# A change to a kernel

A Trainium2 kernel in raw Bass. Each change is traced through the code before it is run; then its result is given, and at the end why.

## The inputs

From the reference program:

~~~python
D_MODEL = 1024
BATCH = 1
SEQ = 512
DEPTH = 2
N_MIXERS = 2
N_LAYERS_A = (DEPTH + 1) // 2
N_LAYERS_B = DEPTH // 2
A_CHUNK = 128
A_D_FFN = 4 * D_MODEL
A_WIDTH = A_D_FFN // 2
A_GROUPS = 8
A_GROUP_DIM = A_WIDTH // A_GROUPS
B_HEAD_DIM = 64
B_HEADS = D_MODEL // (2 * B_HEAD_DIM)
B_V_DIM = 2 * B_HEAD_DIM
Q_BLOCK = 128
REL_BUCKETS = 32
REL_MAX_DISTANCE = 128
FFN_DIM = ((8 * D_MODEL // 3 + 127) // 128) * 128
CONV_WIDTH = 3
DEEPNORM_ALPHA = (2 * DEPTH) ** 0.25
DEEPNORM_BETA = (8 * DEPTH) ** -0.25
LN_EPS = 1e-5
kernel_name = "hybrid_gmlp_diffattn_convffn_deepnorm"
_drawn_inputs = setup_inputs
def setup_inputs(seed: int = 0) -> dict:
    key = jax.random.key(seed)
    ks = jax.random.split(key, 20)
    nrm = jax.random.normal
    f32 = jnp.float32
    x = nrm(ks[0], (BATCH, SEQ, D_MODEL), f32)
    positions = jnp.broadcast_to(jnp.arange(SEQ, dtype=jnp.int32)[None], (BATCH, SEQ))
    rel_bias_table = 0.5 * nrm(ks[1], (REL_BUCKETS, B_HEADS), f32)
    a_w_in = nrm(ks[2], (N_LAYERS_A, D_MODEL, A_D_FFN), f32) * D_MODEL ** -0.5
    a_norm_g = 1.0 + 0.02 * nrm(ks[3], (N_LAYERS_A, A_WIDTH), f32)
    a_norm_b = 0.02 * nrm(ks[4], (N_LAYERS_A, A_WIDTH), f32)
    a_w_s = nrm(ks[5], (N_LAYERS_A, A_GROUPS, A_CHUNK, A_CHUNK), f32) * A_CHUNK ** -0.5
    a_b_s = 1.0 + 0.1 * nrm(ks[6], (N_LAYERS_A, A_GROUPS, A_CHUNK), f32)
    a_w_out = nrm(ks[7], (N_LAYERS_A, A_WIDTH, D_MODEL), f32) * (A_WIDTH ** -0.5 * DEEPNORM_BETA)
    b_w_qkv = nrm(ks[8], (N_LAYERS_B, D_MODEL, 3 * D_MODEL), f32) * D_MODEL ** -0.5
    b_lambda = 0.1 * nrm(ks[9], (N_LAYERS_B, 4, B_HEAD_DIM), f32)
    b_subln_g = 1.0 + 0.02 * nrm(ks[10], (N_LAYERS_B, B_V_DIM), f32)
    b_w_out = nrm(ks[11], (N_LAYERS_B, B_HEADS * B_V_DIM, D_MODEL), f32) * (D_MODEL ** -0.5 * DEEPNORM_BETA)
    f_w_in = nrm(ks[12], (DEPTH, D_MODEL, 2 * FFN_DIM), f32) * D_MODEL ** -0.5
    f_conv_w = nrm(ks[13], (DEPTH, CONV_WIDTH, FFN_DIM), f32) * CONV_WIDTH ** -0.5
    f_conv_b = 0.02 * nrm(ks[14], (DEPTH, FFN_DIM), f32)
    f_w_down = nrm(ks[15], (DEPTH, FFN_DIM, D_MODEL), f32) * (FFN_DIM ** -0.5 * DEEPNORM_BETA)
    ln_g = 1.0 + 0.02 * nrm(ks[16], (DEPTH, 2, D_MODEL), f32)
    ln_b = 0.02 * nrm(ks[17], (DEPTH, 2, D_MODEL), f32)
    return {"x": x, "positions": positions, "rel_bias_table": rel_bias_table,
            "a_w_in": a_w_in, "a_norm_g": a_norm_g, "a_norm_b": a_norm_b,
            "a_w_s": a_w_s, "a_b_s": a_b_s, "a_w_out": a_w_out,
            "b_w_qkv": b_w_qkv, "b_lambda": b_lambda, "b_subln_g": b_subln_g,
            "b_w_out": b_w_out, "f_w_in": f_w_in, "f_conv_w": f_conv_w,
            "f_conv_b": f_conv_b, "f_w_down": f_w_down, "ln_g": ln_g, "ln_b": ln_b}
def setup_inputs(seed=0):
    import zlib
    import numpy as np
    out = dict(_drawn_inputs(seed))
    spreads = {}
    factors = {'a_norm_g': 32.455,
     'a_norm_b': 32.93,
     'b_lambda': 8.0,
     'b_subln_g': 22.298,
     'f_conv_b': 8.0,
     'a_b_s': 3.555}
    for name, (base, spread) in spreads.items():
        noise = np.random.default_rng([zlib.crc32(name.encode()), seed]).standard_normal(out[name].shape)
        drawn = base * np.exp(spread * noise) if base else spread * noise
        out[name] = __import__('jax').numpy.asarray(drawn.astype(out[name].dtype))
    for name, factor in factors.items():
        out[name] = (out[name] * factor).astype(out[name].dtype)
    return out
~~~

## The kernel

This version passes the check below. Parts that the changes do not touch are left out, as marked.

~~~python
import math
from contextlib import ExitStack
import concourse.bass as bass
from concourse import mybir
P = 128
NB = 512
UC = 2048
F32 = mybir.dt.float32
F32R = mybir.dt.float32r
I32 = mybir.dt.int32
ALU = mybir.AluOpType
ACT = mybir.ActivationFunctionType
# ... lines 13 to 25 left out
def encoder_kernel(nc, x, positions, rel_bias_table, a_w_in, a_norm_g, a_norm_b, a_w_s, a_b_s,
                   a_w_out, b_w_qkv, b_lambda, b_subln_g, b_w_out, f_w_in, f_conv_w, f_conv_b,
                   f_w_down, ln_g, ln_b, bounds, out):
    S, D = x.shape[1], x.shape[2]
    TB = S // P
    KD = D // P
# ... lines 32 to 34 left out
    H = rel_bias_table.shape[1]
# ... lines 36 to 42 left out
    NCP = f_conv_w.shape[1] + 1
    SPAN = 2 * S
    U_AV = 0
    U_AU = U_AV + WIDTH * KD // UC
    U_AO = U_AU + WIDTH * KD // UC
    U_F = [U_AO + MA * D // UC, 0]
    U_D = [U_F[0] + 2 * FF * KD // UC, 0]
# ... lines 50 to 53 left out
    U_V67 = U_QK1 + H - 1
    U_BO = U_V67 + 1
    U_F[1] = U_BO + D * KD // UC
    U_D[1] = U_F[1] + 2 * FF * KD // UC
# ... lines 58 to 61 left out
    KB = 1024
# ... lines 63 to 66 left out
    xt_hi = at("xt_hi", 16 * KB, [P, KD, S], F32R)
    xt_lo = at("xt_lo", 32 * KB, [P, KD, S], F32R)
# ... lines 69 to 75 left out
    R_U = 120 * KB
# ... lines 77 to 98 left out
    o_rs = at("o_rs", R_U + 66 * KB, [P, S])
# ... lines 100 to 135 left out
    ones = tiny("ones", [P, P], F32R)
# ... lines 137 to 146 left out
    eps_col = tiny("eps_col", [P, 1])
# ... lines 148 to 166 left out
    with ExitStack() as ctx:
        bank = [ctx.enter_context(nc.psum_tensor(f"bank{b}", [P, NB], F32)) for b in range(8)]
# ... lines 169 to 183 left out
        lam_step, dist_step, flag_done, tab_done = sem("lam_step"), sem("dist_step"), sem("flag_done"), sem("tab_done")
        v_mm, v_act, v_stats, v_mean, v_var, v_rstd = (sem("v_mm"), sem("v_act"), sem("v_stats"), sem("v_mean"),
                                                       sem("v_var"), sem("v_rstd"))
        v_scaled, v_gain, v_ready, vs_hi_done, vs_lo_done = (sem("v_scaled"), sem("v_gain"), sem("v_ready"),
                                                             sem("vs_hi_done"), sem("vs_lo_done"))
        y_half = sem("y_half")
        u_mm, mix_mm, u_act, y_biased, y_done = sem("u_mm"), sem("mix_mm"), sem("u_act"), sem("y_biased"), sem("y_done")
        gate_mm, up_mm, tap_mid, tap_left, tap_right, gelu_done, act_done = (
            sem("gate_mm"), sem("up_mm"), sem("tap_mid"), sem("tap_left"), sem("tap_right"), sem("gelu_done"),
            sem("act_done"))
        bv_mm, bv_hi_done, bv_lo_done = sem("bv_mm"), sem("bv_hi_done"), sem("bv_lo_done")
        q_mm, k_mm, qk_hi_done, qk_lo_done = sem("q_mm"), sem("k_mm"), sem("qk_hi_done"), sem("qk_lo_done")
        sc_mm, sc_done, exp_done = sem("sc_mm"), sem("sc_done"), sem("exp_done")
        rs_done, c1_done, p0_done, mixp_done = sem("rs_done"), sem("c1_done"), sem("p0_done"), sem("mixp_done")
        at_mm, at_hi_done, at_lo_done = sem("at_mm"), sem("at_hi_done"), sem("at_lo_done")
        pv_mm, sq_hi_done, sq_lo_done, ms_mm, ln_done, rs_o_done, o_done = (
            sem("pv_mm"), sem("sq_hi_done"), sem("sq_lo_done"), sem("ms_mm"), sem("ln_done"), sem("rs_o_done"),
            sem("o_done"))
        by_dist_stored, bias_stored, general_stored = sem("by_dist_stored"), sem("bias_stored"), sem("general_stored")
        bias_landed = [sem(f"bias_landed{t}") for t in range(TB)]
        g_step, bias_made = sem("g_step"), sem("bias_made")
# ... lines 205 to 219 stand in the diff
        def hi_of(u):
            if u in (U_BO + 2, U_BO + 3):
                h = H // 2 * (u - U_BO - 2)
                return val_hi[:, h:h + H // 2, :, :].rearrange("p h t n -> p (h t n)")
            if u + 1 in AFTER_OUT or u == U_QK0:
                return x_hi[:, :]
            if u + 2 in AFTER_OUT:
                return y_hi[:, :]
            return w_hi[:, u % 2, :]
        def lo_of(u):
            if u in (U_BO + 2, U_BO + 3):
                h = H // 2 * (u - U_BO - 2)
                return val_lo[:, h:h + H // 2, :, :].rearrange("p h t n -> p (h t n)")
            if u + 1 in AFTER_OUT or u == U_QK0:
                return x_lo[:, :]
            if u + 2 in AFTER_OUT:
                return y_lo[:, :]
            return w_lo[:, u % 2, :]
        def rows_of(u0, j):
            if u0 + j == U_BO + 3:
# ... lines 240 to 254 left out
        def _(sp):
# ... lines 256 to 260 left out
            def cols(w, c, n, k0=0, nk=KD):
# ... lines 262 to 264 left out
            def load_ln(n):
                l, j = n // 2, n % 2
                sp.wait_ge(rows_ready, TB * n) if n else sp.wait_ge(y_done, MA)
                if n == 2:
                    sp.wait_ge(sc_done, 2 * TB * H)
# ... lines 270 to 282 left out
            def load_tokens_side(w, c0, u0, n, done=0):
                for g in range(done // 2, n // 2):
                    for j in range(2):
                        u = u0 + 2 * g + j
                        load_unit(u, cols(w, c0 + NB * g, NB, KD // 2 * j, KD // 2), dst=raw(u, NB))
# ... lines 288 to 322 left out
            def load_bias(h):
                for t in range(TB):
                    if h:
                        sp.wait_ge(sc_done, 2 * TB * (h - 1) + 2 * t + 2)
# ... lines 327 to 338 left out
            load_unit(U_V67, cols(b_w_qkv[0], 2 * D + NB + 2 * P, 2 * P), dst=raw(U_V67, 2 * P))
            load_bias(H - 1)
            load_rows_of(b_w_out[0], U_BO, U_F[1] - U_BO, 2)
# ... lines 342 to 352 left out
        def landed_count(u):
            same = [v for v in range(2 + u % 2, u + 1, 2)]
            return 16 * sum(2 if v == U_QK0 or U_QK1 <= v < U_V67 else 1 for v in same)
        @block.scalar
        def _(act_e):
            def weights(u, i=None, step=0, per=16):
                more = (lambda k: i * k) if step else (lambda k: 0)
                act_e.wait_ge(w_landed[u % 2], landed_count(u) + more(per * step // 2))
                if u in (U_BO + 2, U_BO + 3):
                    act_e.wait_ge(pv_mm, H // 2 * (u - U_BO - 1))
                elif u in (U_F[0] - 2, U_F[0] - 1):
                    act_e.wait_ge(bias_made, 1)
                elif u == U_QK0:
                    act_e.wait_ge(w_used, U_BV)
                elif u in AFTER_OUT or u - 1 in AFTER_OUT:
                    act_e.wait_ge(w_used, u - 3)
                elif u >= 2 and u + 1 not in AFTER_OUT and u + 2 not in AFTER_OUT:
                    act_e.wait_ge(w_used, u - 1 + more(step))
                act_e.copy(hi_of(u), w_raw[:, u % 2, :]).then_inc(w_hi_done, 1)
# ... lines 372 to 403 left out
            def piece(p):
                u, c, n = PIECES[p]
                act_e.wait_ge(w_piece[p], 16)
                ins = act_e.copy(w_hi[:, u, c * n:c * n + n], w_raw[:, u, c * n:c * n + n])
                ins.then_inc(w_hi_done if p in (3, 5) else piece_hi, 1)
# ... lines 409 to 412 left out
            for t in range(TB):
                piece(t)
                x_half(t, 0)
            x_half(0, 1)
            piece(4)
            piece(5)
# ... lines 419 to 466 left out
            def ffn(l):
                u0, f0 = U_F[l], FB * l
                def group(i=None, first=False, last=False):
# ... lines 470 to 476 left out
                    for j in range(2):
# ... lines 478 to 480 left out
                        act_e.activation(conv[:, j, :], bank[j][:, :], ACT.Identity,
                                         bias=conv_col(l, NCP - 1, off + j), scale=conv_col(l, 1, off + j)
# ... lines 483 to 514 left out
            def query_key(h, c):
                act_e.wait_ge(q_mm if c == 0 else k_mm, h + 1)
                if h >= 2 and c == 0:
                    act_e.wait_ge(sc_mm, 2 * TB * (h - 1))
                act_e.activation(qk_hi[:, h % 2, c, :], query_key_bank(c)[:, :], ACT.Copy,
                                 scale=HD ** -0.5 if c == 0 else 1.0).then_inc(qk_hi_done, 1)
            def exps(h, t):
                for j in range(2):
                    act_e.wait_ge(sc_done, 2 * TB * h + 2 * t + j + 1)
                    act_e.activation(prob[:, t, j, :], prob[:, t, j, :], ACT.Exp, bias=nmax[:, t, j:j + 1],
                                     scale=-1.0, accum_out=psums[:, t, j:j + 1]).then_inc(exp_done, 1)
            def probs_hi(h, k):
                act_e.wait_ge(at_mm, TB * h + k + 1)
                if k == 0 and h >= 1:
                    act_e.wait_ge(pv_mm, h)
                    if h < H - 1:
                        act_e.wait_ge(ms_mm, h)
                act_e.copy(at_hi[:, k, :], bank[5 + k % 2][:, :]).then_inc(at_hi_done, 1)
            def squares(h):
                act_e.wait_ge(pv_mm, h + 1)
                if h >= 1:
                    act_e.wait_ge(ms_mm, h)
                act_e.activation(o_sq[:, :], bank[7][:, :], ACT.Square)
# ... lines 538 to 549 stand in the diff
            for n in range(TB):
                values_hi(n)
            weights(U_V45)
            query_key(0, 0)
            query_key(0, 1)
            weights(U_QK1)
            values_hi(TB)
            exps(0, 0)
            exps(0, 1)
            values_hi(TB + 1)
            weights(U_QK1 + 1)
            exps(0, 2)
            exps(0, 3)
            query_key(1, 0)
            query_key(1, 1)
            for h in range(H - 2):
                probs_hi(h, 0)
                probs_hi(h, 1)
# ... lines 568 to 580 stand in the diff
            probs_hi(h, 1)
# ... lines 582 to 588 stand in the diff
            exps(h + 1, 2)
            exps(h + 1, 3)
            values_hi(TB + 3)
            weights(U_BO + 1)
            squares(h)
            h = H - 1
# ... lines 595 to 605 stand in the diff
            stationary(o_t, None, 3, o_done, H, to=rows_of(U_BO, 3)[0])
            weights(U_F[1])
            weights(U_F[1] + 1)
            enter(3, U_F[1])
            ffn(1)
            act_e.wait_ge(tail_ready, 2)
            act_e.dma_start(out[0].rearrange("(t p) d -> t p d", p=P)[TB - 1, :, NB:D - 2 * P],
                            x_tok[:, TB - 1, NB:D - 2 * P]
                            ).then_inc(out_stored, 16)
        @block.vector
        def _(dve):
            def weights(u, dyn=0):
                dve.wait_ge(w_hi_done, u + 1 + dyn)
                if u in (U_BO + 3, U_F[0] + 2, U_F[1], U_F[1] + 2):
                    dve.wait_ge(w_lo_done, u)
                dve.tensor_tensor(lo_of(u), w_raw[:, u % 2, :], hi_of(u), ALU.subtract).then_inc(w_lo_done, 1)
            def split_rows(e, t):
                dve.wait_ge(xt_hi_done, row_count(e, t))
                for h in range(2):
                    ins = dve.tensor_tensor(xt_lo[:, 4 * h:4 * h + 4, t * P:t * P + P],
                                            bank[2 * t + h][:, :].rearrange("p (k n) -> p k n", n=P),
                                            xt_hi[:, 4 * h:4 * h + 4, t * P:t * P + P], ALU.subtract)
                ins.then_inc(xt_lo_done, 1)
            def stationary(src, n, k, i=None, step=0, to=None):
                hi, lo = (s_hi[:, k % 2, :, :], s_lo[:, k % 2, :, :]) if to is None else to
                dyn = i * step if step else 0
                dve.wait_ge(s_hi_done, n + 1 + dyn)
                dve.tensor_tensor(lo, src[:, bass.ds(i * (2 * step) + 2 * k, 2), :] if step else
                                  src[:, 2 * k:2 * k + 2, :], hi, ALU.subtract).then_inc(s_lo_done, 1)
# ... lines 635 to 704 left out
            def piece(p):
                u, c, n = PIECES[p]
                if p in (3, 5):
                    dve.wait_ge(w_hi_done, u + 1)
                else:
                    dve.wait_ge(piece_hi, p + 1 if p < 3 else 4)
                part = slice(c * n, c * n + n)
                ins = dve.tensor_tensor(w_lo[:, u, part], w_raw[:, u, part], w_hi[:, u, part], ALU.subtract)
                ins.then_inc(w_lo_done if p in (3, 5) else piece_lo, 1)
# ... lines 714 to 718 left out
            for t in range(TB):
                piece(t)
                x_half(t, 0)
            x_half(0, 1)
            piece(4)
            piece(5)
# ... lines 725 to 799 left out
            def v_lo(m, i=None):
# ... lines 801 to 803 left out
                hi, lo = gate_rows(m)
                dve.tensor_tensor(lo.rearrange("p t n -> p (t n)"), blk, hi.rearrange("p t n -> p (t n)"),
# ... lines 806 to 862 left out
            S_D[1] = S_BO + U_F[1] - U_BO
# ... lines 864 to 899 left out
            def values_lo(n):
                dve.wait_ge(bv_hi_done, n + 1)
                if n < TB:
                    dve.tensor_tensor(val_lo[:, 0:H // 2, n, :], bank[n][:, :].rearrange("p (k n) -> p k n", n=P),
                                      val_hi[:, 0:H // 2, n, :], ALU.subtract).then_inc(bv_lo_done, 1)
                else:
                    h, t = H // 2 + (n - TB) // 2 * 2, (n - TB) % 2 * 2
                    dve.tensor_tensor(val_lo[:, h:h + 2, t:t + 2, :].rearrange("p h t n -> p t h n"),
                                      pair_bank(n)[:, :].rearrange("p (t h n) -> p t h n", t=2, n=P),
                                      val_hi[:, h:h + 2, t:t + 2, :].rearrange("p h t n -> p t h n"), ALU.subtract
                                      ).then_inc(bv_lo_done, 1)
            def query_key(h, c):
                dve.wait_ge(qk_hi_done, 2 * h + c + 1)
                hi, lo = qk_hi[:, h % 2, c, :], qk_lo[:, h % 2, c, :]
                if c == 0:
                    ins = dve.scalar_tensor_tensor(out=lo, in0=query_key_bank(0)[:, :], scalar=HD ** -0.5, in1=hi,
                                                   op0=ALU.mult, op1=ALU.subtract)
                else:
                    ins = dve.tensor_tensor(lo, query_key_bank(1)[:, :], hi, ALU.subtract)
                ins.then_inc(qk_lo_done, 1)
            def scored(h, t):
# ... lines 921 to 923 left out
                for j in range(2):
                    dve.wait_ge(sc_mm, 2 * TB * h + 2 * t + j + 1)
                    dve.tensor_tensor_reduce(prob[:, t, j, :], score_bank(h, t, j)[:, :], bias_sb[:, t, :], -1.0, 3.0e38,
                                             ALU.add, ALU.min, nmax[:, t, j:j + 1]).then_inc(sc_done, 1)
# ... lines 928 to 940 left out
            def probs_lo(h, k):
                dve.wait_ge(at_hi_done, TB * h + k + 1)
                dve.tensor_tensor(at_lo[:, k, :], bank[5 + k % 2][:, :], at_hi[:, k, :], ALU.subtract
                                  ).then_inc(at_lo_done, 1)
            def values(h):
                dve.wait_ge(rs_o_done, h + 1)
                dve.scalar_tensor_tensor(out=o_t[:, h, :], in0=bank[7][:, :], scalar=sub_g[:, 0:1], in1=o_rs[:, :],
                                         op0=ALU.mult, op1=ALU.mult).then_inc(o_done, 1)
            def square_lo(h):
                dve.wait_ge(sq_hi_done, h + 1)
                hi, lo = squares_of(h)
                dve.tensor_tensor(lo[:, :], o_sq[:, :], hi[:, :], ALU.subtract).then_inc(sq_lo_done, 1)
            for n in range(TB):
                values_lo(n)
            query_key(0, 0)
            query_key(0, 1)
            values_lo(TB)
            scored(0, 0)
            scored(0, 1)
            weighed(0, 0)
            weighed(0, 1)
            values_lo(TB + 1)
            scored(0, 2)
            mixed(0, 0)
            scored(0, 3)
            mixed(0, 1)
            weighed(0, 2)
            mixed(0, 2)
            weighed(0, 3)
            mixed(0, 3)
# ... lines 971 to 982 stand in the diff
                weighed(h + 1, 1)
# ... lines 984 to 1002 stand in the diff
            weighed(h + 1, 1)
            mixed(h + 1, 0)
            stationary(o_t, S_BO, 0)
            mixed(h + 1, 1)
            weighed(h + 1, 2)
            mixed(h + 1, 2)
            weighed(h + 1, 3)
            mixed(h + 1, 3)
            values_lo(TB + 3)
            square_lo(h)
            h = H - 1
            probs_lo(h, 0)
            probs_lo(h, 1)
            stationary(o_t, S_BO + 1, 1)
            values(h - 1)
            probs_lo(h, 2)
            probs_lo(h, 3)
            square_lo(h)
            values(h)
            weights(U_BO + 3)
            stationary(o_t, S_BO + 2, 2)
            stationary(o_t, S_BO + 3, 3, to=rows_of(U_BO, 3))
# ... lines 1025 to 1042 left out
        def _(pe):
            def product(o, a_hi, a_lo, b_hi, b_lo, start, stop, frees=0):
                ins = pe.matmul(o, a_hi, b_hi, start=start, stop=False)
                if frees:
                    ins.then_inc(w_used, frees)
                pe.matmul(o, a_hi, b_lo, start=False, stop=False)
                return pe.matmul(o, a_lo, b_hi, start=False, stop=stop)
            def turn(e, t):
                pe.wait_ge(rows_ready, TB * (e - 1) + t + 1)
                for k in range(KD):
# ... lines 1053 to 1059 left out
            def blocks(o, u, m, n, t0, tn, frees=0, rows=range(KD)):
                hi = hi_of(u).rearrange("p (k n) -> p k n", n=n)
                lo = lo_of(u).rearrange("p (k n) -> p k n", n=n)
                for k in rows:
                    ins = product(o[:, t0:t0 + tn], hi[:, k, m * P:m * P + P], lo[:, k, m * P:m * P + P],
                                  xt_hi[:, k, t0:t0 + tn], xt_lo[:, k, t0:t0 + tn], k == 0, k == KD - 1,
                                  frees if k == 0 else 0)
                return ins
            def half_rows(o, u, half, t, frees=0):
                hi = w_hi[:, u % 2, :].rearrange("p (k n) -> p k n", n=NB)
                lo = w_lo[:, u % 2, :].rearrange("p (k n) -> p k n", n=NB)
                for k in range(KD // 2):
                    kk = KD // 2 * half + k
                    ins = product(o[:, :], xt_hi[:, kk, t * P:t * P + P], xt_lo[:, kk, t * P:t * P + P],
                                  hi[:, k, :], lo[:, k, :], kk == 0, kk == KD - 1, frees if k == 0 else 0)
# ... lines 1075 to 1085 left out
            def tokens_group(g, u0, done, frees, between=None):
                for half in range(2):
# ... lines 1088 to 1090 left out
                    for t in range(TB):
# ... lines 1092 to 1095 left out
                        ins = half_rows(bank[4 * (g % 2) + t], u0 + 2 * g + half, half, t,
                                        (1 if half else frees) if t == 0 else 0)
# ... lines 1098 to 1102 left out
            def out_unit(u0, j, ts, start=False, stop=False, frees=0, halves=(0, 1)):
                u = u0 + j
                hi = hi_of(u).rearrange("p (k n) -> p k n", n=D)
                lo = lo_of(u).rearrange("p (k n) -> p k n", n=D)
                rows_hi, rows_lo = rows_of(u0, j)
                for t in ts:
                    for h in halves:
                        for k in range(2):
                            c = slice(NB * h, NB * h + NB)
                            ins = product(bank[2 * t + h][:, :], rows_hi[:, k, t * P:t * P + P],
                                          rows_lo[:, k, t * P:t * P + P], hi[:, k, c], lo[:, k, c],
                                          start and k == 0, stop and k == 1, frees)
                            frees = 0
                        if stop:
                            ins.then_inc(acc_done, 1)
            def outward(u0, n, s0, e, first=1):
                held = 3 if e is None else 2
                loops = (n - 1 - held) // 2
                if loops > 1:
                    with pe.Fori(0, loops) as i:
                        for j in range(1, 3):
                            out_ready(u0, s0, j, i * 2)
                            out_unit(u0, j, range(TB), frees=1)
                for j in range(first + (2 * loops if loops > 1 else 0), n - held):
                    out_ready(u0, s0, j)
                    out_unit(u0, j, range(TB), frees=1)
                if e is None:
                    out_ready(u0, s0, n - 3)
                    out_unit(u0, n - 3, (0, 1), frees=1)
                    out_ready(u0, s0, n - 2)
                    out_unit(u0, n - 2, (0, 1))
                    out_ready(u0, s0, n - 1)
                    out_unit(u0, n - 1, (0, 1), stop=True)
                    for t in range(2, TB):
                        for h in range(2):
                            out_unit(u0, n - 3, (t,), halves=(h,))
                            out_unit(u0, n - 2, (t,), halves=(h,))
                            out_unit(u0, n - 1, (t,), stop=True, halves=(h,))
                else:
                    out_ready(u0, s0, n - 2)
                    out_unit(u0, n - 2, (0,), frees=1)
                    out_ready(u0, s0, n - 1)
                    out_unit(u0, n - 1, (0,), stop=True)
                    out_unit(u0, n - 2, (1,))
                    out_unit(u0, n - 1, (1,), stop=True)
                    out_unit(u0, n - 2, (2, 3))
                    turn(e, 0)
                    out_unit(u0, n - 1, (2,), stop=True)
                    turn(e, 1)
                    out_unit(u0, n - 1, (3,), stop=True)
# ... lines 1153 to 1185 left out
            def constant_products(n):
                for _ in range(n):
                    pe.matmul(bank[3][:, 0:P], ones[:, :], ones[:, :], start=True, stop=True)
# ... lines 1189 to 1229 left out
            def gate(k, i=None, frees=0, js=range(2)):
                dyn = 0 if i is None else i * 4
                unit_ready(U_AU + k, 0 if i is None else i * 2)
                for j in js:
# ... lines 1234 to 1238 left out
                    blocks(bank[2 * (k % 2) + j], U_AU + k, j, 2 * P, 0, S, frees if j == 0 else 0).then_inc(u_mm, 1)
            def mix(k, i=None, frees=1):
                dyn = 0 if i is None else i * 4
                for j in range(2):
# ... lines 1243 to 1246 left out
                    elif m == 0:
# ... lines 1248 to 1251 left out
                    for t in range(TB):
                        part = mix_part(j, t // 2)[:, :, t % 2 * P:t % 2 * P + P]
                        ins = pe.matmul(part, rows_hi[:, t, :], both, start=True, stop=False)
                        if frees and j == t == 0:
                            ins.then_inc(w_used, frees)
                        ins = pe.matmul(part[:, 0, :], rows_lo[:, t, :], both[:, 0, :], start=False, stop=True)
                    ins.then_inc(mix_mm, 1)
            gate(0, frees=1)
            gate(1, frees=1)
# ... lines 1261 to 1268 left out
            mix(N_AU - 2, frees=0)
# ... lines 1270 to 1274 left out
            S_D[1] = S_BO + U_F[1] - U_BO
            out_ready(U_AO, S_AO, 0)
            pe.wait_ge(u_act, MA - 2)
            out_unit(U_AO, 0, (0,), start=True)
            pe.wait_ge(u_act, MA)
            out_unit(U_AO, 0, (1,), start=True)
            pe.wait_ge(y_done, MA)
            out_unit(U_AO, 0, (2, 3), start=True)
            outward(U_AO, U_F[0] - U_AO, S_AO, 1)
            def ffn(l, e):
                u0, f0 = U_F[l], FB * l
                def first_blocks(c, j, t0, frees=0):
                    ins = blocks(bank[2 * c + j], u0 + c, j, 2 * P, t0, 2 * P, frees)
# ... lines 1288 to 1307 left out
                            if c == 0:
                                pe.wait_ge(tap_right, f0 + j + 1 + i * 2)
                            else:
                                pe.wait_ge(act_done, f0 + j + 1 + i * 2)
                            ins = blocks(bank[2 * c + j], u0 + c, j, 2 * P, 0, S, 1 if j == 0 else 0)
                            ins.then_inc(gate_mm if c == 0 else up_mm, 1)
                out_ready(U_D[l], S_D[l], 0)
                out_unit(U_D[l], 0, (2, 3), start=True, frees=1)
                pe.wait_ge(act_done, f0 + FB)
                out_unit(U_D[l], 0, (0, 1), start=True)
                if l == 0:
                    outward(U_D[0], U_BV - U_D[0], S_D[0], 2)
                else:
                    outward(U_D[1], U_END - U_D[1], S_D[1], None)
            ffn(0, 1)
            tokens_first(2, U_BV, bv_mm)
            pe.wait_ge(xt_lo_done, row_count(2, 3))
            def project(h, c, ks, frees=0):
                u = qk_unit(h)
                if ks[0] == 0:
# ... lines 1328 to 1340 stand in the diff
            def value_pair(u, t, frees=0):
                n = (TB if u == U_V45 else TB + 2) + t // 2
                if t == 0:
                    unit_ready(u)
                    if u == U_V45:
# ... lines 1346 to 1354 stand in the diff
                    ins = product(pair_bank(n)[:, t % 2 * 2 * P:t % 2 * 2 * P + 2 * P], xt_hi[:, k, t * P:t * P + P],
                                  xt_lo[:, k, t * P:t * P + P], hi[:, k, :], lo[:, k, :], k == 0, k == KD - 1,
                                  frees if k == 0 else 0)
                if t % 2:
                    ins.then_inc(bv_mm, 1)
            def scores(h, t):
                if t == 0:
                    pe.wait_ge(qk_lo_done, 2 * h + 2)
                    if h == 0:
# ... lines 1364 to 1376 stand in the diff
                            qk_hi[r, h % 2, 1, :], qk_lo[r, h % 2, 1, :], True, True).then_inc(sc_mm, 1)
            def turn_probs(h, k, frees=0):
                n = TB * h + k
                if n >= 2:
                    pe.wait_ge(at_lo_done, n - 1)
                else:
                    pe.wait_ge(bv_lo_done, TB + 2)
                for t in range(TB):
                    if k == 0:
                        pe.wait_ge(mixp_done, TB * h + t + 1)
                    ins = pe.transpose(bank[5 + k % 2][:, t * P:t * P + P], prob[:, t, 0, k * P:k * P + P],
                                       ident[:, :])
                    if k == t == 0 and frees:
                        ins.then_inc(w_used, frees)
                ins.then_inc(at_mm, 1)
            def values(h, k):
                if k == 0:
                    pe.wait_ge(bv_lo_done, TB if h < H // 2 else TB + 2 if h < H // 2 + 2 else TB + 3)
                    if h >= 1:
                        pe.wait_ge(o_done, h)
                if k == 2 and h >= H // 2 + 2:
                    pe.wait_ge(bv_lo_done, TB + 4)
                pe.wait_ge(at_lo_done, TB * h + k + 1)
                ins = product(bank[7][:, :], val_hi[:, h, k, :], val_lo[:, h, k, :], at_hi[:, k, :], at_lo[:, k, :],
                              k == 0, k == TB - 1)
                if k == TB - 1:
# ... lines 1403 to 1417 stand in the diff
                value_pair(U_V45, t, 1 if t == 0 else 0)
                value_pair(U_V45, t + 1)
                scores(0, t)
                scores(0, t + 1)
            project(1, 0, range(KD), 1)
            project(1, 1, range(KD))
            for h in range(H - 2):
                turn_probs(h, 0, 1)
                turn_probs(h, 1)
# ... lines 1427 to 1441 stand in the diff
            value_pair(U_V67, 0)
            turn_probs(h, 2)
            turn_probs(h, 3)
# ... lines 1445 to 1465 stand in the diff
            out_ready(U_BO, S_BO, 1)
            out_unit(U_BO, 1, (0,))
            for k in range(TB):
                values(h, k)
            out_unit(U_BO, 1, (1,))
            mean_square(h)
            pe.wait_ge(at_lo_done, TB * H)
            out_unit(U_BO, 0, (2,), start=True, halves=(1,))
            out_unit(U_BO, 0, (3,), start=True, halves=(0,))
            out_unit(U_BO, 1, (2,), halves=(1,))
            out_unit(U_BO, 1, (3,), halves=(0,))
            pe.wait_ge(ln_done, H)
            out_unit(U_BO, 0, (2,), start=True, halves=(0,))
            pe.wait_ge(o_done, H)
            out_unit(U_BO, 0, (3,), start=True, halves=(1,))
            out_unit(U_BO, 1, (2,), frees=1, halves=(0,))
            out_unit(U_BO, 1, (3,), halves=(1,))
            outward(U_BO, U_F[1] - U_BO, S_BO, 3, first=2)
            ffn(1, 3)
        @block.gpsimd
        def _(pool):
# ... lines 1487 to 1522 left out
            pool.memset(ones[:, :].bitcast(F32), 1.0 / P).then_inc(ones_made, 1)
            pool.memset(ident[:, :], 0.0).then_inc(pool_init, 1)
            pool.memset(neg_half[:, :], -0.5).then_inc(pool_init, 1)
            pool.memset(eps_col[:, :], LN_EPS)
# ... lines 1527 to 1580 left out
            def piece(u, c):
                if c == 0:
                    pool.wait_ge(w_hi_done, u + 1)
                    pool.wait_ge(w_lo_done, u)
                part = slice(c * NB, c * NB + NB)
                ins = pool.tensor_tensor(lo_of(u)[:, part], w_raw[:, u % 2, part], hi_of(u)[:, part], ALU.subtract)
                if c == 3:
                    ins.then_inc(w_lo_done, 1)
            def weights(u):
                for c in range(4):
                    piece(u, c)
            def shares(h, t):
                pool.wait_ge(rs_done, TB * h + t + 1)
                pool.tensor_scalar(prob[:, t, 0, :], prob[:, t, 0, :], rsum[:, t, 0:1], 1.0, ALU.mult, ALU.mult
                                   ).then_inc(p0_done, 1)
            weights(U_F[0])
            weights(U_F[0] + 1)
            for t in range(TB):
                rstd(0, t)
            weights(U_BV)
            weights(U_BV + 1)
            for t in range(TB):
                rstd(1, t)
            weights(U_QK0)
            weights(U_V45)
            weights(U_QK1)
            u = U_QK1 + 1
            shares(0, 0)
            shares(0, 1)
            piece(u, 0)
            piece(u, 1)
            shares(0, 2)
            piece(u, 2)
            shares(0, 3)
# ... lines 1615 to 1631 stand in the diff
            for n in range(2, 2 * DEPTH):
                for t in range(TB):
                    rstd(n, t)
_INS = ['x', 'positions', 'rel_bias_table', 'a_w_in', 'a_norm_g', 'a_norm_b', 'a_w_s', 'a_b_s', 'a_w_out',
        'b_w_qkv', 'b_lambda', 'b_subln_g', 'b_w_out', 'f_w_in', 'f_conv_w', 'f_conv_b', 'f_w_down', 'ln_g', 'ln_b']
def kernel(**inputs):
    import numpy as _np
    import concourse.bacc as _bacc
    from concourse import mybir as _mybir
    from concourse.bass_utils import run_bass_kernel_spmd as _run
    nc = _bacc.Bacc("TRN2", target_bir_lowering=False, num_devices=1)
    arrays, args = {}, []
    given = {name: _np.ascontiguousarray(inputs[name]) for name in _INS}
    given["bucket_bounds"] = _np.array(bucket_bounds(), dtype=_np.float32)
    for name, a in given.items():
        arrays[f"in_{name}_dram"] = a
        args.append(nc.dram_tensor(f"in_{name}_dram", a.shape, _mybir.dt.from_np(a.dtype), kind="ExternalInput").ap())
    shape = given["x"].shape
    args.append(nc.dram_tensor("out_0_dram", shape, _mybir.dt.float32, kind="ExternalOutput").ap())
    encoder_kernel(nc, *args)
    r = _run(nc, [arrays], core_ids=[0])
    return r.results[0]["out_0_dram"]
~~~

## The check

Each version is built for the chip and then run in the instruction-level simulator with its race detector on. The run must end, and the outputs must be finite and agree with the reference within bounds. A version can fail by a data race, a semaphore race, a deadlock, NaN or inf, wrong values, a read of memory that it has not written, or a refusal by the build. The simulator fills memory that was never written with NaN and refuses most reads of bytes that still belong to an earlier tile.

## Change 1, to the kernel above

~~~diff
--- before.py
+++ after.py
@@ -205,15 +205,15 @@
         def qk_unit(h):
             return U_QK1 + h - 1 if h else U_QK0
         def query_key_bank(c):
-            return bank[2 * c]
+            return bank[3 * c]
         def score_bank(h, t, j):
             if h == 0:
                 return bank[(1, 4)[j] if t % 2 else 2 + j]
-            return bank[((2, 3), (1, 4), (5, 6), (2, 3))[t][j]]
+            return bank[((2, 3), (1, 4), (5, 6), (0, 2))[t][j]]
         def pair_bank(n):
-            return bank[5 + n - TB if n < TB + 2 else 0]
-        def square_bank(h):
-            return bank[0 if h < H - 2 else 4]
+            return bank[5 + n - TB if n < TB + 2 else 3 * (n - TB - 2)]
+        def square_bank():
+            return bank[4]
         def squares_of(h):
             return (sq_hi, sq_lo) if h < H - 2 else (sz_hi, sz_lo)
         AFTER_OUT = (U_F[0], U_BV, U_F[1], U_END)
@@ -538,12 +538,13 @@
                 if h >= H - 2:
                     act_e.wait_ge(mixp_done, TB * (H - 1) + 1)
                 act_e.activation(squares_of(h)[0][:, :], bank[7][:, :], ACT.Square).then_inc(sq_hi_done, 1)
-            def root(h):
+            def log(h):
                 act_e.preload_act_table_set("natural_log")
                 act_e.wait_ge(ms_mm, h + 1)
                 if h >= 1:
                     act_e.wait_ge(o_done, h)
-                act_e.activation(o_rs[:, :], square_bank(h)[:, :], ACT.Ln, bias=eps_col[:, 0:1]).then_inc(ln_done, 1)
+                act_e.activation(o_rs[:, :], square_bank()[:, :], ACT.Ln, bias=eps_col[:, 0:1]).then_inc(ln_done, 1)
+            def root(h):
                 act_e.wait_ge(ln_done, h + 1)
                 act_e.activation(o_rs[:, :], o_rs[:, :], ACT.Exp, scale=-0.5).then_inc(rs_o_done, 1)
             weights(U_QK0)
@@ -568,13 +569,14 @@
                 weights(U_QK1 + h + 2)
                 probs_hi(h, 2)
                 probs_hi(h, 3)
-                exps(h + 1, 0)
-                exps(h + 1, 1)
-                exps(h + 1, 2)
+                if h:
+                    log(h - 1)
+                query_key(h + 2, 0)
+                if h:
+                    root(h - 1)
+                for t in range(TB):
+                    exps(h + 1, t)
                 squares(h)
-                query_key(h + 2, 0)
-                exps(h + 1, 3)
-                root(h)
                 query_key(h + 2, 1)
             h = H - 2
             probs_hi(h, 0)
@@ -582,7 +584,9 @@
             weights(U_BO)
             probs_hi(h, 2)
             probs_hi(h, 3)
+            log(h - 1)
             values_hi(TB + 2)
+            root(h - 1)
             exps(h + 1, 0)
             exps(h + 1, 1)
             stationary(o_t, None, 0, o_done, 2)
@@ -595,11 +599,13 @@
             probs_hi(h, 0)
             probs_hi(h, 1)
             stationary(o_t, None, 1, o_done, 4)
+            log(h - 1)
             root(h - 1)
             probs_hi(h, 2)
             probs_hi(h, 3)
             weights(U_BO + 2)
             squares(h)
+            log(h)
             root(h)
             weights(U_BO + 3)
             stationary(o_t, U_BO + 1, 2, o_done, 6)
@@ -971,12 +977,13 @@
             query_key(1, 0)
             for h in range(H - 2):
                 query_key(h + 1, 1)
-                probs_lo(h, 0)
-                probs_lo(h, 1)
-                probs_lo(h, 2)
-                probs_lo(h, 3)
+                for k in range(TB):
+                    probs_lo(h, k)
+                query_key(h + 2, 0)
                 scored(h + 1, 0)
                 scored(h + 1, 1)
+                if h:
+                    values(h - 1)
                 scored(h + 1, 2)
                 weighed(h + 1, 0)
                 scored(h + 1, 3)
@@ -984,19 +991,18 @@
                 mixed(h + 1, 0)
                 mixed(h + 1, 1)
                 weighed(h + 1, 2)
-                square_lo(h)
-                query_key(h + 2, 0)
                 mixed(h + 1, 2)
                 weighed(h + 1, 3)
                 mixed(h + 1, 3)
-                values(h)
+                square_lo(h)
             h = H - 2
             query_key(h + 1, 1)
             for k in range(TB):
                 probs_lo(h, k)
+            values_lo(TB + 2)
             scored(h + 1, 0)
-            values_lo(TB + 2)
             scored(h + 1, 1)
+            values(h - 1)
             scored(h + 1, 2)
             weighed(h + 1, 0)
             scored(h + 1, 3)
@@ -1328,13 +1334,13 @@
                     if c == 0:
                         unit_ready(u)
                     if h == 0:
-                        pe.wait_ge(bv_lo_done, 2 * c + 1)
+                        pe.wait_ge(bv_lo_done, 3 * c + 1)
                     elif c == 1:
-                        pe.wait_ge(sc_done, 2 * TB * (h - 1) + (5 if h == 1 else 7))
-                    elif h < 3:
+                        pe.wait_ge(sc_done, 2 * TB * (h - 1) + (6 if h == 1 else 2))
+                    else:
                         pe.wait_ge(qk_lo_done, 2 * h - 1)
-                    else:
-                        pe.wait_ge(ln_done, h - 2)
+                        if h >= 3:
+                            pe.wait_ge(sc_done, 2 * TB * (h - 1))
                 ins = blocks(query_key_bank(c), u, c, 2 * P, 0, S, frees, ks)
                 if ks[-1] == KD - 1:
                     ins.then_inc(q_mm if c == 0 else k_mm, 1)
@@ -1346,9 +1352,9 @@
                         pe.wait_ge(xt_lo_done, row_count(2, 3))
                     else:
                         pe.wait_ge(qk_lo_done, 2 * H - 1)
-                        pe.wait_ge(ln_done, H - 2)
+                        pe.wait_ge(sc_done, 2 * TB * (H - 1))
                 if t == 2 and u == U_V67:
-                    pe.wait_ge(bv_lo_done, TB + 3)
+                    pe.wait_ge(sc_done, 2 * TB * (H - 1) + 2)
                 hi = w_hi[:, u % 2, :].rearrange("p (k n) -> p k n", n=2 * P)
                 lo = w_lo[:, u % 2, :].rearrange("p (k n) -> p k n", n=2 * P)
                 for k in range(KD):
@@ -1364,13 +1370,20 @@
                         pe.wait_ge(bv_lo_done, TB)
                     else:
                         pe.wait_ge(sc_done, 2 * TB * h)
+                if t == 1 and h >= 2:
+                    pe.wait_ge(ln_done, h - 1)
                 if t == 2 and h:
                     pe.wait_ge(at_lo_done, TB * h)
                 for j in range(2):
                     if h == 0 and t >= 2:
                         pe.wait_ge(sc_done, 2 * t + j - 3)
+                    elif t == 3 and j == 0:
+                        if h < H - 1:
+                            pe.wait_ge(qk_lo_done, 2 * h + 3)
+                        else:
+                            pe.wait_ge(bv_lo_done, TB + 3)
                     elif t == 3:
-                        pe.wait_ge(sc_done, 2 * TB * h + j + 1)
+                        pe.wait_ge(sc_done, 2 * TB * h + 1)
                     r = slice(HD * j, HD * j + HD)
                     q = slice(t * P, t * P + P)
                     product(score_bank(h, t, j)[:, :], qk_hi[r, h % 2, 0, q], qk_lo[r, h % 2, 0, q],
@@ -1403,15 +1416,12 @@
                     ins.then_inc(pv_mm, 1)
             def mean_square(h):
                 pe.wait_ge(sq_lo_done, h + 1)
-                if h < H - 2:
-                    pe.wait_ge(qk_lo_done, 2 * h + 5)
-                else:
-                    pe.wait_ge(sc_done, 2 * TB * H)
-                if h == H - 1:
+                pe.wait_ge(sc_done, 2 * TB * (h + 1) + 4 if h < H - 2 else 2 * TB * H)
+                if h:
                     pe.wait_ge(ln_done, h)
                 hi, lo = squares_of(h)
-                pe.matmul(square_bank(h)[:, :], ones[:, :], hi[:, :], start=True, stop=False)
-                pe.matmul(square_bank(h)[:, :], ones[:, :], lo[:, :], start=False, stop=True).then_inc(ms_mm, 1)
+                pe.matmul(square_bank()[:, :], ones[:, :], hi[:, :], start=True, stop=False)
+                pe.matmul(square_bank()[:, :], ones[:, :], lo[:, :], start=False, stop=True).then_inc(ms_mm, 1)
             project(0, 0, range(KD), 1)
             project(0, 1, range(KD))
             for t in range(0, TB, 2):
@@ -1427,15 +1437,14 @@
                 project(h + 2, 0, range(0, 3))
                 turn_probs(h, 2)
                 turn_probs(h, 3)
-                project(h + 2, 0, range(3, 6))
+                project(h + 2, 0, range(3, KD))
                 for t in range(TB):
                     scores(h + 1, t)
+                project(h + 2, 1, range(0, 3))
                 for k in range(TB):
                     values(h, k)
-                project(h + 2, 0, range(6, KD))
-                project(h + 2, 1, range(0, 4))
+                project(h + 2, 1, range(3, KD))
                 mean_square(h)
-                project(h + 2, 1, range(4, KD))
             h = H - 2
             turn_probs(h, 0, 1)
             turn_probs(h, 1)
@@ -1445,21 +1454,21 @@
             value_pair(U_V67, 1)
             for t in range(TB):
                 scores(h + 1, t)
-            value_pair(U_V67, 2)
             values(h, 0)
             values(h, 1)
+            value_pair(U_V67, 2)
             value_pair(U_V67, 3)
             out_ready(U_BO, S_BO, 0)
-            pe.wait_ge(sc_done, 2 * TB * H)
-            out_unit(U_BO, 0, (1,), start=True, frees=1)
+            pe.wait_ge(sc_done, 2 * TB * H - 1)
+            out_unit(U_BO, 0, (0,), start=True, frees=1)
             values(h, 2)
             values(h, 3)
             h = H - 1
             turn_probs(h, 0)
             turn_probs(h, 1)
             pe.wait_ge(bv_lo_done, TB + 4)
-            pe.wait_ge(sc_done, 2 * TB * (H - 1) + 7)
-            out_unit(U_BO, 0, (0,), start=True)
+            pe.wait_ge(sc_done, 2 * TB * H)
+            out_unit(U_BO, 0, (1,), start=True)
             mean_square(h - 1)
             turn_probs(h, 2)
             turn_probs(h, 3)
@@ -1615,17 +1624,9 @@
             piece(u, 3)
             for h in range(1, H):
                 u = U_QK1 + h + 1
-                piece(u, 0)
-                piece(u, 1)
-                shares(h, 0)
-                piece(u, 2)
-                shares(h, 1)
-                if h == H - 1:
-                    piece(u, 3)
-                shares(h, 2)
-                if h < H - 1:
-                    piece(u, 3)
-                shares(h, 3)
+                weights(u)
+                for t in range(TB):
+                    shares(h, t)
             weights(U_BO + 1)
             weights(U_BO + 2)
             weights(U_F[1] + 1)
~~~

### Trace

1. Hunks in order, with H=8, TB=4, KD=8.
 - Bank maps: the key projection moves from bank 2 to bank 3. For h≥1, scores at t=3 use banks (0,2). The V67 pairs use banks 0 and 3. Squares always use bank 4.
 - ACT: `root` is split into `log` and `root`. Both now run one head later, around `query_key(h + 2, 0)`. All `exps` come before `squares`.
 - ACT tail: `log(h-1)`, `root(h-1)` and `log(h)` are placed explicitly.
 - DVE: `query_key(h + 2, 0)` precedes `scored(h+1,0)`, `values(h - 1)` follows `scored(h+1,1)`, `square_lo(h)` is last, and `values_lo(TB+2)` is earlier.
 - PE waits change in `project`, `value_pair`, `scores` and `mean_square`.
 - PE order: c=0 of the projection finishes before the scores, and c=1 is split around `values`. In the tail, `out_unit` for t=0 and t=1 swap.
 - Pool: `weights(u)` comes whole before the four `shares`.

2. Bank 0, start. `project(0,0)` waits `bv_lo_done` ≥ 1, so bank 0's value block has been read. `project(1,0)` waits `qk_lo_done` ≥ 1 and `project(2,0)` waits ≥ 3, which is `query_key(1,0)`. Head 0's scores use only banks 1 to 4. These are ordered.

3. Bank 0, middle. Can `project(4,0)` (trip h=2) overwrite scores not yet read? Bank 0 was last written by `scores(2,3)` j=0, read as sc_done 23. The wait is `sc_done` ≥ 2·4·3 = 24, plus `qk_lo_done` ≥ 7. Next, `scores(3,3)` j=0 overwrites the projection of head 4 and waits `qk_lo_done` ≥ 2·3+3 = 9, which is `query_key(4,0)` low. The low part itself waits for the high part, so ACT's read is covered too.

4. Does that wait close a cycle? The DVE issues `query_key(h + 2, 0)` before `scored(h+1,0)` and needs ACT's high part. ACT's high part waits q_mm, which completes before the scores on PE, and `sc_mm` ≥ 8(h+1), the scores of heads 0..h from the trip before. ACT first runs `log(h-1)`, which needs ms_mm ≥ h from the end of the previous PE trip. It also needs o_done ≥ h-1, which is `values(h-2)` in the previous DVE trip. No edge points forward.

5. Bank 3. `project(0,1)` waits bv_lo_done ≥ 4, the bank 3 block. `project(1,1)` waits sc_done ≥ 6; scores(0,2) j=1 in bank 3 is exactly number 6. For h≥2 the wait is 8(h-1)+2, which is `scored(h-1,0)` j=1. `scores(h,0)` writes bank 3 after `qk_lo_done` ≥ 2h+2. In trip h the key projection follows `scores(h+1,0)`, and DVE reaches `scored(h+1,0)` without needing it. ACT needs k_mm only at the end of the trip.

6. Banks 2 and 1. `scores(h,0)` waits sc_done ≥ 8h, covering t=3 j=1 of the old head. t=3 j=1 waits 8h+1, which is exactly t=0 j=0 in bank 2. Bank 1 has only t=1 scores, covered by 8h.

7. Bank 4 carries scores t=1 and squares. Trip h=2: `mean_square(1)` wrote it in trip 1, and `scores(3,1)` waits `ln_done` ≥ 2, which is `log(1)`. `mean_square(2)` waits sc_done ≥ 28, which is scored(3,1) j=1, and ln_done ≥ 2. First trip: scores(1,1) has no square before it, and `mean_square(0)` waits 12 = scored(1,1) j=1. Tail: scores(7,1) waits 6, `mean_square(6)` waits 64 and 6, `mean_square(7)` waits 7. The output block t=2, half 0 (bank 4) waits `ln_done` ≥ 8. Every reuse has a completion behind it.

8. Banks 5 and 6. `scores(h,2)` keeps `at_lo_done` ≥ 4h. `turn_probs(h,0)` waits mixp_done ≥ 4h+1, and for h≥1 DVE issues `scored(h,2)` and `scored(h,3)` before the first `mixed`, as the previous order had it.

9. Bank 7 now stays live longer, because `values(h-1)` moves a trip later. PE `values(h,0)` waits o_done ≥ h. The DVE product runs after `scored(h+1,1)` and waits rs_o_done ≥ h. `root(h-1)` needs ln_done ≥ h and `query_key(h+2,0)` on ACT. None of these needs PE's `values(h)`, and all scores precede it on PE. Neither a deadlock nor an overwrite.

10. `o_rs` is single. `log(h)` waits o_done ≥ h, so `values(h-1)` has read it. `root` still waits `ln_done` ≥ h+1, so the same-engine read of Ln's output has its semaphore. The Trainium skill's ScalarE activation page warns that a function absent from the active table set gives garbage. It also says a compiler back-end pass puts a load before each activation that needs one. The query copy between Ln and Exp is filler present in every set.

11. `o_sq`, `sq_hi` and `sq_lo`: `squares(h)` waits ms_mm ≥ h, hence sq_lo of the prior head. The late `square_lo(h)` precedes DVE's next `probs_lo`, and `mean_square(h)` ends the PE trip. `probs_hi(h+1,0)` retains pv_mm and ms_mm. The exact address overlap is in lines left out; `o_rs` was already live beside the head 7 probabilities.

12. V67 pairs. Pair 6 into bank 0 waits qk_lo_done ≥ 15 and sc_done ≥ 56. Its readers are `values_hi(6)` and `values_lo(6)`, which DVE now runs before `scored(7,0)`. `scores(7,3)` j=0 waits bv_lo_done ≥ 7. ACT reaches `values_hi(6)` after `log(5)`, which needs only trip 5 work. Pair 7 into bank 3 waits sc_done ≥ 58. The removed bv_lo_done wait protected the old shared bank 0, and the banks now differ. `values(6,2)` still waits bv_lo_done ≥ 8.

13. Output tail. `out_unit` t=0 uses banks 0 and 1. The wait 63 is scored(7,3) j=0, the last reader of bank 0. Its `frees=1` follows `value_pair(U_V67, 3)`, so the slot release is true. t=1 uses banks 2 and 3 with sc_done ≥ 64 and bv_lo_done ≥ 8. ACT `log(6)` then needs `mean_square(6)` and o_done ≥ 6; DVE `values(5)` gives 6. `log(7)` needs o_done ≥ 7, and DVE `values(6)` comes before the head 7 squares. This chain terminates.

14. Pool and weights. Pool h=1 takes U_QK1+2, converted by ACT in trip 0. Pool h=7 takes U_BO, converted in ACT h=6 before the head 7 exponentials. So `weights(u)` waits on nothing that needs `shares(h)`. For h≥1 the final piece now precedes the shares, so `project(h+2,0)` gets its unit. `turn_probs(h,0,1)` frees a unit after both halves of `project(h+1,1)`. The SP loop is partly left out; its visible bias wait is on the previous head's scores.

15. Arithmetic. `project` still covers k 0–2 then 3–7 for c=0, and 0–2 then 3–7 for c=1: all eight, with start at k=0 and stop at k=7. Between the c=1 parts only bank 7 is written, and between the c=0 parts only banks 5 and 6. A start there clears bits only in its own bank, by the Trainium skill's PSUM page. All printed calls of `square_bank` lost their argument consistently.

16. No fault was found. The riskiest new access is the shared use of bank 0 by head h+2's queries and head h+1's last scores. It is closed by `pe.wait_ge(qk_lo_done, 2 * h + 3)` one way and `pe.wait_ge(sc_done, 2 * TB * (h - 1))` the other. The remaining doubt is unseen lines such as `values_hi` and the address map. The forecast is a pass.

Verdict before the run: it passes the check (chance of passing: 85 in 100).

### Result

The version passed the check. It also gave the right result on a Trainium2 chip.

## Why change 1 passed

A near version deadlocked:

~~~text
DeadlockException: Deadlock detected!
simulate(): machine quiescent with 16 timeline(s) still parked — deadlock:
  core 0 I-1295: parked on SemWait { wait: SyncWait { sync_type: semaphore, id: 174, ant_name: Some("bv_mm"), wait_mode: sem_ge_imm, wait_value: Some(8), wait_reg: None }, receive_overhead_ns: 8 }
  core 0 I-2840: parked on SemWait { wait: SyncWait { sync_type: semaphore, id: 175, ant_name: Some("bv_hi_done"), wait_mode: sem_ge_imm, wait_value: Some(8), wait_reg: None }, receive_overhead_ns: 7 }
[cut]
~~~

From that version to this one:

~~~diff
--- before.py
+++ after.py
@@ -212,5 +212,5 @@
             return bank[((2, 3), (1, 4), (5, 6), (0, 2))[t][j]]
         def pair_bank(n):
-            return bank[5 + n - TB if n < TB + 2 else 0]
+            return bank[5 + n - TB if n < TB + 2 else 3 * (n - TB - 2)]
         def square_bank():
             return bank[4]
@@ -1355,5 +1355,5 @@
                         pe.wait_ge(sc_done, 2 * TB * (H - 1))
                 if t == 2 and u == U_V67:
-                    pe.wait_ge(sc_done, 2 * TB * H - 1)
+                    pe.wait_ge(sc_done, 2 * TB * (H - 1) + 2)
                 hi = w_hi[:, u % 2, :].rearrange("p (k n) -> p k n", n=2 * P)
                 lo = w_lo[:, u % 2, :].rearrange("p (k n) -> p k n", n=2 * P)
@@ -1455,17 +1455,19 @@
             for t in range(TB):
                 scores(h + 1, t)
-            for k in range(TB):
-                values(h, k)
+            values(h, 0)
+            values(h, 1)
             value_pair(U_V67, 2)
             value_pair(U_V67, 3)
             out_ready(U_BO, S_BO, 0)
-            pe.wait_ge(sc_done, 2 * TB * H)
-            out_unit(U_BO, 0, (1,), start=True, frees=1)
+            pe.wait_ge(sc_done, 2 * TB * H - 1)
+            out_unit(U_BO, 0, (0,), start=True, frees=1)
+            values(h, 2)
+            values(h, 3)
             h = H - 1
             turn_probs(h, 0)
             turn_probs(h, 1)
             pe.wait_ge(bv_lo_done, TB + 4)
-            pe.wait_ge(sc_done, 2 * TB * (H - 1) + 7)
-            out_unit(U_BO, 0, (0,), start=True)
+            pe.wait_ge(sc_done, 2 * TB * H)
+            out_unit(U_BO, 0, (1,), start=True)
             mean_square(h - 1)
             turn_probs(h, 2)
~~~

The place most easily broken is the PE order in head 6. `values(h, 2)` with h = 6 runs `pe.wait_ge(bv_lo_done, TB + 4)`, which is 8. The eighth increment comes from `values_lo(TB + 3)`, which waits `bv_hi_done` ≥ 8. That count needs ACT's `values_hi(TB + 3)`, whose body is not printed. The message shows an instruction parked on `bv_mm` ≥ 8. `bv_mm` counts 4 token blocks, 2 pairs of `U_V45` and 2 of `U_V67`, so the eighth is issued by `value_pair(U_V67, 3)`.

The near version issued `for k in range(TB): values(h, k)` before `value_pair(U_V67, 2)` and `value_pair(U_V67, 3)`. PE then stopped at k = 2, ahead of the only instruction that could release it. The message names both downstream waits; the PE wait is cut off, so it is read from the code.

Here only `values(h, 0)` and `values(h, 1)` come first, needing `bv_lo_done` ≥ 7, which the first `U_V67` pair supplies. Both later `value_pair` calls precede `values(h, 2)`. The kernel before the change kept that order too.

The rule comes from the code: an in-order PE stream must not wait for a count produced by its own later instruction. The near version on a chip: not run.

The trace in hindsight. Step 6's "Bank 1 has only t=1 scores" is false for head 0: `score_bank` puts its t=3 scores in banks 1 and 4 too, which step 7's description of bank 4 also omits. The wait `sc_done` ≥ 8 before `scores(1,0)` covers them, so the conclusions stand. Steps 3, 5, 7 and 12 closed the real bank risks, and their counts (24, 9, 6, 28, 56, 58) recount correctly. The trace only partly reached the deadlock risk. Step 12 quotes that `values(6,2)` "still waits bv_lo_done ≥ 8", but does not set it against the PE position of `value_pair(U_V67, 3)`. Step 13's "This chain terminates" covers only the `log` and `o_done` waits. Step 11's overlap of `o_rs` and the body of `values_hi` rested on left-out lines. The simulator pass settles those for these inputs there, and the chip run gave the right result.

To carry over. When PE calls are reordered around a value projection, take each semaphore count a call waits for, trace it through ACT and DVE to the PE instruction that starts it, and check that this instruction stands earlier on PE.
